# A change to a kernel

A Trainium2 kernel in raw Bass. Each change is traced through the code before it is run; then its result is given, and at the end why.

## The inputs

From the reference program:

~~~python
D_MODEL = 1024
BATCH = 1
SEQ = 256
DEPTH = 2
N_MIXERS = 2
N_DIFF = (DEPTH + 1) // 2
N_RET = DEPTH // 2
DA_HEADS = 8
DA_HEAD_DIM = 64
DA_V_DIM = 2 * DA_HEAD_DIM
Q_BLOCK = 128
RET_HEADS = 4
RET_DK = 256
RET_DV = 512
RET_CHUNK = 128
N_EXPERTS = 64
TOP_K = 8
N_GROUPS = 8
TOPK_GROUPS = 4
EXPERT_FF = 256
SHARED_FF = 256
ROUTED_SCALE = 2.5
DISPATCH_BLOCK = 128
EPS = 1e-6
kernel_name = "hybrid_diffattn_retnet_moe_adaln"
_drawn_inputs = setup_inputs
def setup_inputs(seed: int = 0) -> dict:
    key = jax.random.key(seed)
    ks = jax.random.split(key, 25)
    D, F, SF, E = D_MODEL, EXPERT_FF, SHARED_FF, N_EXPERTS
    nrm = lambda k, shape, s: jax.random.normal(k, shape, jnp.float32) * s
    gain = lambda k, shape: 1.0 + 0.02 * jax.random.normal(k, shape, jnp.float32)
    ret_in = 2 * RET_HEADS * RET_DK + 2 * RET_HEADS * RET_DV
    return {
        "x": nrm(ks[0], (BATCH, SEQ, D), 1.0),
        "c": nrm(ks[1], (BATCH, D), 1.0),
        "norm_mix": gain(ks[2], (DEPTH, D)),
        "norm_ffn": gain(ks[3], (DEPTH, D)),
        "ada_w": nrm(ks[4], (DEPTH, D, 6 * D), 0.5 * D ** -0.5),
        "ada_b": nrm(ks[5], (DEPTH, 6 * D), 0.02),
        "da_w_in": nrm(ks[6], (N_DIFF, D, 6 * DA_HEADS * DA_HEAD_DIM), D ** -0.5),
        "da_w_out": nrm(ks[7], (N_DIFF, DA_HEADS * DA_V_DIM, D), (DA_HEADS * DA_V_DIM) ** -0.5),
        "da_lq1": nrm(ks[8], (N_DIFF, DA_HEAD_DIM), 0.1),
        "da_lk1": nrm(ks[9], (N_DIFF, DA_HEAD_DIM), 0.1),
        "da_lq2": nrm(ks[10], (N_DIFF, DA_HEAD_DIM), 0.1),
        "da_lk2": nrm(ks[11], (N_DIFF, DA_HEAD_DIM), 0.1),
        "da_subln": gain(ks[12], (N_DIFF, DA_V_DIM)),
        "ret_w_in": nrm(ks[13], (N_RET, D, ret_in), D ** -0.5),
        "ret_w_out": nrm(ks[14], (N_RET, RET_HEADS * RET_DV, D), (RET_HEADS * RET_DV) ** -0.5),
        "ret_gn": gain(ks[15], (N_RET, RET_HEADS * RET_DV)),
        "router_w": nrm(ks[16], (DEPTH, D, E), D ** -0.5),
        "router_b": nrm(ks[17], (DEPTH, E), 0.01),
        "exp_w1": nrm(ks[18], (DEPTH, E, D, F), D ** -0.5),
        "exp_w3": nrm(ks[19], (DEPTH, E, D, F), D ** -0.5),
        "exp_w2": nrm(ks[20], (DEPTH, E, F, D), F ** -0.5),
        "sh_w1": nrm(ks[21], (DEPTH, D, SF), D ** -0.5),
        "sh_w3": nrm(ks[22], (DEPTH, D, SF), D ** -0.5),
        "sh_w2": nrm(ks[23], (DEPTH, SF, D), SF ** -0.5),
        "final_norm": gain(ks[24], (D,)),
    }
def setup_inputs(seed=0):
    import zlib
    import numpy as np
    out = dict(_drawn_inputs(seed))
    spreads = {}
    factors = {'da_lk1': 4.382, 'da_lq2': 4.776, 'ret_gn': 6.727, 'final_norm': 2.847}
    for name, (base, spread) in spreads.items():
        noise = np.random.default_rng([zlib.crc32(name.encode()), seed]).standard_normal(out[name].shape)
        drawn = base * np.exp(spread * noise) if base else spread * noise
        out[name] = __import__('jax').numpy.asarray(drawn.astype(out[name].dtype))
    for name, factor in factors.items():
        out[name] = (out[name] * factor).astype(out[name].dtype)
    return out
~~~

## The kernel

This version passes the check below. Parts that the changes do not touch are left out, as marked.

~~~python
import math
from contextlib import ExitStack
import concourse.bass as bass
# ... lines 4 to 9 stand in the diff
AX_X = mybir.AxisListType.X
P = 128
EPS = 1e-6
RING = 12
TW = 2048
SLOTS = 64
DA_HEADS, DA_DH = 8, 64
# ... lines 17 to 21 left out
AT_PROJ = [2, 5, 8, 11]
# ... lines 23 to 40 left out
def trunk(nc, x, c, norm_mix, norm_ffn, ada_w, ada_b, da_w_in, da_w_out, da_lq1, da_lk1, da_lq2, da_lk2,
          da_subln, ret_w_in, ret_w_out, ret_gn, router_w, router_b, exp_w1, exp_w3, exp_w2,
          sh_w1, sh_w3, sh_w2, final_norm, out):
    _, T, D = x.shape
    TC, KD = T // P, D // P
    E = router_w.shape[2]
    PAIRS = E // 2
    NH = D // 512
    LAM_INIT = 0.8 - 0.6 * math.exp(-0.3 * 0)
    DEPTH = 2
    DA_ITEMS = 2 * DA_HEADS
    order, MOE0 = plan_stream()
    where = {key: n for n, key in enumerate(order) if key[0] != "pad"}
    loads = [sum(1 for m in range(n % RING, n + 1, RING) if order[m][0] != "pad") for n in range(len(order))]
    assert all(MOE0[l] % 3 == 0 for l in range(DEPTH))
# ... lines 56 to 70 stand in the diff
        ident16 = sb("ident16", [P, P], BF16)
        dist = sb("dist", [P, T])
        slot_no = sb("slot_no", [P, SLOTS])
        pass_base = sb("pass_base", [P, 4, 4])
        before = sb("before", [P, GROUPS, GROUPS])
# ... lines 76 to 83 left out
        subs = sb("subs", [P, 1])
        gn = sb("gn", [P, 16])
        rw = sb("rw", [P, DEPTH, KD, E])
# ... lines 87 to 91 left out
        rs = sb("rs", [P, 16])
        banks = [ctx.enter_context(nc.psum_tensor(f"bank{i}", [P, 512], F32)) for i in range(8)]
        mod_dram = nc.dram_tensor("mod_dram", [DEPTH, 6, D], F32, kind="Internal").ap()
# ... lines 95 to 103 left out
        lprod = arena[:, 11520:11648].rearrange("p (i n) -> p i n", i=2)
        qT = arena[:, 0:2048].rearrange("p (k t) -> p k t", k=8)
# ... lines 106 to 119 stand in the diff
        xg = arena[:, 3072:4096].rearrange("p (k n) -> p k n", k=KD)
        y = arena[:, 4096:5632].bitcast(BF16).rearrange("p (r d) -> p r d", r=3)
# ... lines 122 to 153 left out
        c_in, consts_in, late_consts_in, x_in = sem("c_in"), sem("consts_in"), sem("late_consts_in"), sem("x_in")
        rows0_in, rowsA_in, rowsB_in = sem("rows0_in"), sem("rowsA_in"), sem("rowsB_in")
        pool_consts, pool_step = sem("pool_consts"), sem("pool_step")
        rows_zero = sem("rows_zero")
        c_silu, cb_ready = sem("c_silu"), sem("cb_ready")
        ada_done, bank_rows_read, rows_ready, row0_ready = (
# ... lines 160 to 173 stand in the diff
        decay_arg, decay_exp, decay_ready = sem("decay_arg"), sem("decay_exp"), sem("decay_ready")
        out_done, x_new = sem("out_done"), sem("x_new")
        part_hi, rest_ready, part_mid, parts_ready = (sem(n) for n in ("part_hi", "rest_ready", "part_mid", "parts_ready"))
        logits_done, scores_ready, chosen_ready, ranks_done, route_ready = (
            sem(n) for n in ("logits_done", "scores_ready", "chosen_ready", "ranks_done", "route_ready"))
        sh_up, sh_silu, sh_ready, sh_down = (sem(n) for n in ("sh_up", "sh_silu", "sh_ready", "sh_down"))
# ... lines 180 to 187 left out
        def tile_src(key):
            kind, l, i = key
# ... lines 190 to 195 left out
            if kind == "mix_out":
                w = (da_w_out if l == 0 else ret_w_out)[0]
                return w[i * 256:(i + 1) * 256, :].rearrange("(b p) n -> p b n", p=P)
# ... lines 199 to 211 stand in the diff
            def one(n):
                if n >= RING:
                    sp.wait_ge(tiles_used, n - RING + 1)
                sp.dma_start(tile_in(n) if order[n][0] != "mix_out" and order[n][0:3:2] != ("shared", 2) else tile_out(n),
                             tile_src(order[n])).then_inc(landed[n % RING], 16)
            at = 0
            for l in range(DEPTH):
# ... lines 219 to 231 left out
                at = MOE0[l] + 3 * E
        @block.gpsimd
        def _(pool):
            steps = [0]
            def step(ins):
                ins.then_inc(pool_step, 1)
                steps[0] += 1
                pool.wait_ge(pool_step, steps[0])
# ... lines 240 to 261 left out
            def store_rows(l, first, at, count):
                pool.wait_ge(rows_ready, at + count)
                for q in range(4):
                    pool.dma_start(mod_dram[l, first:first + count].rearrange("s (q n) -> q s n", q=4)[q:q + 1],
# ... lines 266 to 272 stand in the diff
                               ).then_inc(mod_T_in[2 * l + first // 3], 16)
            for hd in range(RET_HEADS):
                nc.gpsimd.iota(decay[:, hd, :], pattern=[[1, T]], base=0, channel_multiplier=-1,
                               allow_small_or_imprecise_dtypes=True).then_inc(decay_arg, 1)
            pool.wait_ge(decay_exp, RET_HEADS)
            for hd in range(RET_HEADS):
# ... lines 279 to 284 stand in the diff
            turn_mods(1, 0)
            turn_mods(0, 3)
            spread(0, 2, 4, gate_and_moe_mods)
            store_rows(1, 4, 8, 2)
            pool.wait_ge(rows_stored, 192)
            turn_mods(1, 3)
            pool.wait_ge(x_new, 2)
# ... lines 292 to 297 stand in the diff
                with pool.Fori(0, PAIRS) as q:
                    n = pool.value_load(npass[0:1, bass.ds(q, 1)], min_val=1, max_val=4)
                    with pool.Fori(0, n) as i:
# ... lines 301 to 307 left out
                        for j in range(2):
                            for tc in range(TC):
                                m = TC * j + tc
                                ins = nc.gpsimd.tensor_scalar(Pg[:, tc, SLOTS * j:SLOTS * (j + 1)], slot_no[:, :],
# ... lines 312 to 321 stand in the diff
            act.dma_start(X[:, :, :], x[0].rearrange("(c p) d -> p c d", p=P)).then_inc(x_in, 16)
            for i, v in enumerate((da_lq1, da_lk1, da_lq2, da_lk2)):
                act.dma_start(lvec[:, i, :], v.broadcast_to([P, DA_DH])).then_inc(consts_in, 16)
            act.dma_start(subg[:, :], da_subln.rearrange("a p -> p a"), allow_slow_non_contiguous=True).then_inc(consts_in, 16)
            act.wait_ge(rows_zero, 1)
# ... lines 327 to 334 left out
            norms = [0]
            def norm_stats():
# ... lines 337 to 345 left out
                nc.scalar.activation(rs[:, 0:TC], ss[:, 0:TC], ACT.Sqrt).then_inc(root, 1)
                norms[0] += 1
            def evict_hT():
                n = norms[0] - 1
                act.wait_ge(mod_T_in[n], 1 if n == 0 else 16)
                for m in (0, 2):
# ... lines 352 to 361 stand in the diff
                act.wait_ge(decay_arg, hd + 1)
                nc.scalar.activation(decay[:, hd, :], decay[:, hd, :], ACT.Exp, scale=log_g).then_inc(decay_exp, 1)
# ... lines 364 to 379 left out
            proj = [0]
            def evict_proj(dst, func=None):
                act.wait_ge(proj_done, proj[0] + 1)
                src = banks[3 + proj[0] % 4][:, :].rearrange("p (m t) -> p m t", m=2)
                if func is None:
                    nc.scalar.copy(dst, src).then_inc(proj_out, 1)
                else:
                    nc.scalar.activation(dst, src, func).then_inc(proj_out, 1)
                proj[0] += 1
                release(1)
            def mixer_out(l, tiles):
# ... lines 391 to 399 stand in the diff
                act.wait_ge(h_full, l + 1)
                nc.scalar.copy(parts[:, :, 0, :], h).then_inc(part_hi, 1)
                act.wait_ge(rest_ready, l + 1)
                nc.scalar.copy(parts[:, :, 1, :], h).then_inc(part_mid, 1)
                act.wait_ge(sh_up, l + 1)
# ... lines 405 to 412 left out
                with act.Fori(0, PAIRS) as q:
                    n = act.value_load(npass[0:1, bass.ds(q, 1)], min_val=1, max_val=4)
                    with act.Fori(0, n) as i:
# ... lines 416 to 425 left out
                        for hf in range(NH):
                            act.wait_ge(u[f"bank{hf}_read"], g + 2)
                            nc.scalar.copy(y[:, 1, 512 * hf:512 * hf + 512], y_rest[:, hf, :]).then_inc(u["y_mid"], 1)
                        act.reg_add(unit, unit, 1)
            def evict_aT(n):
                act.wait_ge(a_turned, n + 1)
# ... lines 432 to 438 stand in the diff
                elif i < 8:
# ... lines 440 to 448 stand in the diff
                act.dma_start(nrowA[32 * q:32 * q + 1, 0, :], norm_ffn[0:1, 256 * q:256 * (q + 1)]).then_inc(rowsA_in, 16)
            for n in range(2 * DA_HEADS):
                W = P * (1 + n % 2)
                if n >= 2 and n - 2 in AT_ITEM:
                    act.wait_ge(ada_done, 6 + AT_ITEM.index(n - 2) + 1)
# ... lines 454 to 460 left out
            evict_aT(2 * DA_HEADS - 1)
            for k, at in enumerate(AT_ITEM):
# ... lines 463 to 478 stand in the diff
                elif i < 8:
                    evict_proj(kT[:, 2 * (i - 4):2 * (i - 4) + 2, :])
                elif i < 16:
# ... lines 482 to 487 stand in the diff
                if n >= 1:
                    act.wait_ge(o_sumsq, n)
                nc.scalar.activation(ret_junk, banks[5 + n % 2][:, :], ACT.Square, accum_out=ss[:, n:n + 1]
                                     ).then_inc(o_sumsq, 1)
# ... lines 492 to 497 stand in the diff
            for tc in range(TC):
                act.wait_ge(h_ready, 2 * 4 + tc + 1)
# ... lines 500 to 502 left out
        def _(pe):
            def ada(l, s, bank):
                tiles = [where["ada", l, 4 * s + q] for q in range(4)]
# ... lines 506 to 512 left out
            norms = [0]
            def turn_h():
                pe.wait_ge(h_ready, TC * (norms[0] + 1))
                for m in range(4):
                    for kk in range(2):
                        for tc in range(TC):
                            ins = nc.tensor.transpose(
                                banks[m][:, T * kk + P * tc:T * kk + P * tc + P],
                                h[:, tc, :].rearrange("t (p k) -> t k p", k=KD)[:, 2 * m + kk, :], ident[:, :])
# ... lines 522 to 572 stand in the diff
                nc.tensor.matmul(banks[3][:, E:2 * E], ones[:, :], mb[:, 0, :], start=True, stop=False)
                nc.tensor.matmul(banks[3][:, E:2 * E], upper[:, :], mb[:, 1, :], start=False, stop=True)
                nc.tensor.matmul(banks[3][0:1, 2 * E:3 * E], ones[:, 0:1], mb[:, 0, :], start=True, stop=False)
# ... lines 576 to 579 left out
                w = tile_out(where["shared", l, 2])
                for tc in range(TC):
                    for hf in range(NH):
                        for b in range(2):
                            ins = nc.tensor.matmul(banks[4 + NH * tc + hf][:, :], shT[:, b, P * tc:P * tc + P],
                                                   w[:, b, 512 * hf:512 * hf + 512], start=(b == 0), stop=False,
                                                   skip_group_check=True)
                ins.then_inc(sh_down, 1)
                u = U[l]
                def combine(tc, last=False):
                    for hf in range(NH):
                        for r in range(3):
                            ins = nc.tensor.matmul(banks[4 + NH * tc + hf][:, :], S[:, P * tc:P * tc + P],
                                                   y[:, r, 512 * hf:512 * hf + 512], start=False, stop=(last and r == 2),
                                                   skip_group_check=True)
# ... lines 595 to 599 left out
                with pe.Fori(0, PAIRS // 2) as it:
# ... lines 601 to 607 stand in the diff
                        n = pe.value_load(npass[0:1, bass.ds(it * 2 + pair, 1)], min_val=1, max_val=4)
# ... lines 609 to 724 left out
            pe.wait_ge(o_normed, 1)
            pe.wait_ge(bank_rows_read, len(LATER))
            for m in range(4):
                for hh in range(2):
# ... lines 729 to 736 stand in the diff
            for i in range(24):
                project(1, i, token_major=(8 <= i < 16))
            pe.wait_ge(proj_out, 36)
            def ret_scores(hd):
                if hd >= 2:
                    pe.wait_ge(s_ready, DA_ITEMS + hd - 1)
                bank = banks[hd % 2]
# ... lines 744 to 749 left out
            def ret_attend(hd):
# ... lines 751 to 758 left out
                nc.tensor.matmul(banks[6][:, :], ret_s[:, T:T + P], v[1], start=False, stop=True).then_inc(pv_done, 1)
# ... lines 760 to 763 left out
                ret_attend(hd)
# ... lines 765 to 777 stand in the diff
            steps = [0]
            def step(ins):
                ins.then_inc(dve_step, 1)
                steps[0] += 1
                dve.wait_ge(dve_step, steps[0])
# ... lines 783 to 788 left out
            norms = [0]
            def norm_root(last=False):
# ... lines 791 to 795 left out
                if not last:
                    for tc in range(TC):
                        nc.vector.tensor_scalar(h[:, tc, :], X[:, tc, :], rs[:, tc:tc + 1], None, ALU.mult).then_inc(h_ready, 1)
                norms[0] += 1
            def evict_hT():
                n = norms[0] - 1
                dve.wait_ge(mod_T_in[n], 1 if n == 0 else 16)
                for m in (1, 3):
# ... lines 804 to 831 stand in the diff
                nc.vector.tensor_tensor(h, h, parts[:, :, 0, :], ALU.subtract).then_inc(rest_ready, 1)
                dve.wait_ge(rest_ready, l + 1)
                dve.wait_ge(part_mid, l + 1)
                nc.vector.tensor_tensor(parts[:, :, 2, :], h, parts[:, :, 1, :], ALU.subtract).then_inc(parts_ready, 1)
                dve.wait_ge(scores_ready, l + 1)
                dve.wait_ge(late_consts_in, 16 * 5)
# ... lines 838 to 873 left out
                step(nc.vector.tensor_tensor(wrest, weight, wparts[:, :, :, 0], ALU.subtract))
                step(nc.vector.tensor_copy(wparts[:, :, :, 1], wrest))
# ... lines 876 to 881 stand in the diff
                nc.vector.memset(y_rest[:, 1, 0:1], 0.0).then_inc(u["bank1_read"], 1)
                dve.wait_ge(sh_silu, l + 1)
                nc.vector.tensor_tensor(shT, sg.rearrange("p (b t) -> p b t", b=2),
                                        banks[1][:, :].rearrange("p (b t) -> p b t", b=2), ALU.mult).then_inc(sh_ready, 1)
# ... lines 886 to 944 left out
            def later_rows(k):
                l, sec = LATER[k]
                if k == 0:
                    dve.wait_ge(rowsB_in, 16 * 12)
                if k == 4:
                    dve.wait_ge(rowsA_in, 16 * 8)
                bias = browA[:, sec - 2, :] if l == 0 else browB[:, sec, :]
                dve.wait_ge(ada_done, 2 + k + 1)
                ins = nc.vector.tensor_tensor(mrow[:, k, :], banks[7 * (1 - k % 2)][:, 0:256], bias, ALU.add)
                ins.then_inc(bank_rows_read, 1)
                dve.wait_ge(bank_rows_read, k + 1)
                if sec % 3 == 1:
                    gain = nrowA[:, 0, :] if l == 0 else nrowB[:, sec // 3, :]
                    nc.vector.scalar_tensor_tensor(out=mrow[:, k, :], in0=mrow[:, k, :], scalar=1.0, in1=gain,
# ... lines 959 to 966 stand in the diff
                step(nc.vector.reciprocal(soft[:, 2, n, :], soft[:, 1, n, :]))
                step(nc.vector.tensor_tensor(soft[:, 2, n, 1:2], soft[:, 2, n, 1:2], nlam[:, :], ALU.mult))
# ... lines 969 to 1007 left out
            nc.vector.tensor_scalar(ss[:, :], ss[:, :], 1.0 / P, EPS, ALU.mult, ALU.add).then_inc(o_meansq, 1)
            dve.wait_ge(o_root, 1)
            step(nc.vector.reciprocal(rs[:, :], rs[:, :]))
# ... lines 1011 to 1022 stand in the diff
                if hd >= 1:
                    dve.wait_ge(pv_done, DA_ITEMS + 2 * hd)
                nc.vector.scalar_tensor_tensor(out=ret_s[:, 0:T], in0=banks[hd % 2][:, 0:T], scalar=RET_DK ** -0.5,
                                               in1=decay[:, hd, :], op0=ALU.mult, op1=ALU.mult)
                nc.vector.scalar_tensor_tensor(out=ret_s[:, T:T + P], in0=banks[hd % 2][:, T:T + P], scalar=RET_DK ** -0.5,
                                               in1=decay[:, hd, 0:P], op0=ALU.mult, op1=ALU.mult).then_inc(s_ready, 1)
            dve.wait_ge(o_sumsq, 2 * RET_HEADS)
            nc.vector.tensor_scalar(ss[:, 0:8], ss[:, 0:8], 1.0 / 512, EPS, ALU.mult, ALU.add).then_inc(o_meansq, 1)
            dve.wait_ge(o_root, 2)
            step(nc.vector.reciprocal(rs[:, 0:8], rs[:, 0:8]))
            dve.wait_ge(o_ready, DA_ITEMS + 2 * RET_HEADS)
            for n in range(2 * RET_HEADS):
                ins = nc.vector.tensor_scalar(ret_o[:, n % 2, n // 2, :], ret_o[:, n % 2, n // 2, :], rs[:, n:n + 1], None, ALU.mult)
# ... lines 1036 to 1051 stand in the diff
        "exp_w2", "sh_w1", "sh_w3", "sh_w2", "final_norm"]
_OUTS = [((1, 256, 1024), "float32")]
# ... lines 1054 to 1071 left out
~~~

## The check

Each version is built for the chip and then run in the instruction-level simulator with its race detector on. The run must end, and the outputs must be finite and agree with the reference within bounds. A version can fail by a data race, a semaphore race, a deadlock, NaN or inf, wrong values, a read of memory that it has not written, or a refusal by the build. The simulator fills memory that was never written with NaN and refuses most reads of bytes that still belong to an earlier tile.

## Change 1, to the kernel above

~~~diff
--- before.py
+++ after.py
@@ -4,6 +4,7 @@
 from concourse import mybir
 F32 = mybir.dt.float32
 BF16 = mybir.dt.bfloat16
+F32R = mybir.dt.float32r
 I32 = mybir.dt.int32
 ALU = mybir.AluOpType
 ACT = mybir.ActivationFunctionType
@@ -56,15 +57,22 @@
     with ExitStack() as ctx:
         def sb(name, shape, dt=F32):
             return ctx.enter_context(nc.sbuf_tensor(name, shape, dt))
+        def sb2(name, width):
+            with nc.sbuf_tensor(name + "_r", [P, width], F32R) as as_f32r:
+                pass
+            return sb(name, [P, width]), as_f32r
         def sem(name):
             return ctx.enter_context(nc.semaphore(name))
-        ring = sb("ring", [P, RING * TW])
+        ring, ring_r = zip(*(sb2(f"ring{i}", 3 * TW) for i in range(RING // 3)))
         X = sb("X", [P, TC, D])
-        HH = sb("HH", [P, 2 * TC * D])
+        HH, HH_r = sb2("HH", 2 * TC * D)
         h = HH[:, 0:TC * D].rearrange("p (c d) -> p c d", c=TC)
-        hT = HH[:, TC * D:].rearrange("p (k t) -> p k t", k=KD)
-        mods = sb("mods", [P, 6, D])
-        arena = sb("arena", [P, 12288])
+        hT_hi = HH_r[:, TC * D:].rearrange("p (k t) -> p k t", k=KD)
+        mods, mods_r = sb2("mods", 6 * D)
+        gains = mods[:, :].rearrange("p (s d) -> p s d", s=6)
+        hT_full = mods[:, 0:2 * D].rearrange("p (k t) -> p k t", k=KD)
+        hT_lo = mods_r[:, 0:2 * D].rearrange("p (k t) -> p k t", k=KD)
+        arena, arena_r = sb2("arena", 12288)
         ident = sb("ident", [P, P])
         upper = sb("upper", [P, P], BF16)
         ones = sb("ones", [P, P], BF16)
@@ -106,14 +114,24 @@
         kT = arena[:, 2048:4096].rearrange("p (k t) -> p k t", k=8)
         da_v = arena[:, 4096:6144].rearrange("p (c d) -> p c d", c=TC)
         da_o = arena[:, 6144:8192].rearrange("p (c h d) -> p c h d", c=TC, h=DA_HEADS)
-        da_oT = arena[:, 0:2048].rearrange("p (h t) -> p h t", h=DA_HEADS)
+        da_oT = arena_r[:, 0:2048]
         da_s = arena[:, 10240:11264].rearrange("p (b m k) -> p b m k", b=2, m=2)
         da_a = arena[:, 11264:11776].rearrange("p (b k) -> p b k", b=2)
         da_aT = arena[:, 11776:12288].rearrange("p (b k q) -> p b k q", b=2, k=2)
         ret_v = arena[:, 4096:8192].rearrange("p (c d) -> p c d", c=TC)
         ret_sg = arena[:, 8192:12288].rearrange("p (c t) -> p c t", c=16)
-        ret_yT = arena[:, 0:4096].rearrange("p (c t) -> p c t", c=16)
+        ret_yT = arena_r[:, 0:4096]
         ret_o = HH[:, :].rearrange("p (c h d) -> p c h d", c=TC, h=RET_HEADS)
+        oT_full_at = {0: arena[:, 2048:4096], 1: arena[:, 4096:8192]}
+        oT_lo = {0: arena_r[:, 2048:4096], 1: arena_r[:, 4096:8192]}
+        high = {("mix_in", 0): (arena_r[:, 10240:12288], arena_r[:, 6144:8192]),
+                ("mix_in", 1): (mods_r[:, 3 * D:5 * D], HH_r[:, 0:2 * D]),
+                ("mix_out", 0): (arena_r[:, 4096:6144], arena_r[:, 10240:12288]),
+                ("mix_out", 1): (mods_r[:, 3 * D:5 * D], arena_r[:, 8192:10240]),
+                ("shared", 0): (arena_r[:, 10240:12288], arena_r[:, 3072:5120]),
+                ("shared", 1): (arena_r[:, 10240:12288], arena_r[:, 3072:5120])}
+        rw_hi = arena_r[:, 8736:9248].rearrange("p (k e) -> p k e", k=KD)
+        rw_lo = arena_r[:, 9248:9760].rearrange("p (k e) -> p k e", k=KD)
         da_sq = arena[:, 2048:4096].rearrange("p (c h d) -> p c h d", c=TC, h=DA_HEADS)
         ret_junk = cb.rearrange("p k m -> p (k m)").bitcast(BF16)
         parts = arena[:, 0:3072].bitcast(BF16).rearrange("p (c r d) -> p c r d", c=TC, r=3)
@@ -160,14 +178,16 @@
             sem(n) for n in ("ada_done", "bank_rows_read", "rows_ready", "row0_ready"))
         mod_T_in = [sem(f"mod_T_in{n}") for n in range(4)]
         h_full = sem("h_full")
+        w_hi, w_lo, w_lo_pool, rw_split, oT_full, oT_hi, oT_split = (
+            sem(n) for n in ("w_hi", "w_lo", "w_lo_pool", "rw_split", "oT_full", "oT_hi", "oT_split"))
         rows0_turned, rows_stored = sem("rows0_turned"), sem("rows_stored")
         gate_and_moe_mods, last_gain = sem("gate_and_moe_mods"), sem("last_gain")
-        sumsq, meansq, root, h_ready, h_turned, hT_act, hT_dve = (
-            sem(n) for n in ("sumsq", "meansq", "root", "h_ready", "h_turned", "hT_act", "hT_dve"))
+        sumsq, meansq, root, h_ready, h_turned, hT_act, hT_dve, hT_rounded, hT_split = (
+            sem(n) for n in ("sumsq", "meansq", "root", "h_ready", "h_turned", "hT_act", "hT_dve", "hT_rounded", "hT_split"))
         proj_done, proj_out = sem("proj_done"), sem("proj_out")
         scored, s_ready, exp_done, a_ready, a_turned, aT_ready, pv_done, o_ready = (
             sem(n) for n in ("scored", "s_ready", "exp_done", "a_ready", "a_turned", "aT_ready", "pv_done", "o_ready"))
-        o_meansq, o_root, o_normed, o_turned, oT_ready = (
+        o_meansq, o_root, o_normed, o_turned, oT_unused = (
             sem(n) for n in ("o_meansq", "o_root", "o_normed", "o_turned", "oT_ready"))
         o_sumsq = sem("o_sumsq")
         lam_sums, lam_exp = sem("lam_sums"), sem("lam_exp")
@@ -199,13 +219,25 @@
             w = (sh_w1, sh_w3, sh_w2)[i][l]
             return w.rearrange("(p k) n -> p k n", k=KD) if i < 2 else w.rearrange("(p b) n -> p b n", b=2)
         def slot(n):
-            return ring[:, (n % RING) * TW:(n % RING + 1) * TW]
+            return ring[n % RING // 3][:, (n % 3) * TW:(n % 3 + 1) * TW]
+        def slot_r(n):
+            return ring_r[n % RING // 3][:, (n % 3) * TW:(n % 3 + 1) * TW]
         def tile_in(n):
             return slot(n).rearrange("p (k n) -> p k n", k=KD)
         def tile_out(n):
             return slot(n).rearrange("p (b n) -> p b n", b=2)
         def arrived(eng, n):
             eng.wait_ge(landed[n % RING], 16 * loads[n])
+        split = [("mix_in", 0, i) for i in range(12)] + [("mix_out", 0, i) for i in range(4)] + [("shared", 0, i) for i in range(2)]
+        split += [("mix_in", 1, i) for i in range(24)] + [("mix_out", 1, i) for i in range(8)] + [("shared", 1, i) for i in range(2)]
+        by_pool = [("shared", l, 1) for l in range(DEPTH)]
+        by_dve = [key for key in split if key not in by_pool]
+        def parts_of(key):
+            kind, l, i = key
+            hi, lo = high[kind, l][i % 2], slot_r(where[key])
+            if kind == "mix_out":
+                return [a.rearrange("p (b n) -> p b n", b=2) for a in (hi, lo)]
+            return [a.rearrange("p (k n) -> p k n", k=KD) for a in (hi, lo)]
         block = ctx.enter_context(nc.Block())
         @block.sync
         def _(sp):
@@ -266,7 +298,7 @@
                                    mrow[32 * q:32 * q + 1, at:at + count, :]).then_inc(rows_stored, 16)
             def spread(l, first, count, done):
                 for s in range(first, first + count):
-                    pool.dma_start(mods[:, s, :], mod_dram[l, s:s + 1, :].broadcast_to([P, D])).then_inc(done, 16)
+                    pool.dma_start(gains[:, s, :], mod_dram[l, s:s + 1, :].broadcast_to([P, D])).then_inc(done, 16)
             def turn_mods(l, first):
                 pool.dma_start(mod_T[:, l, first:first + 2, :],
                                mod_dram[l, first:first + 2].rearrange("s (p k) -> p s k", k=KD)
@@ -279,6 +311,8 @@
                 ins = nc.gpsimd.affine_select(out=decay[:, hd, :], in_=decay[:, hd, :], compare_op=ALU.is_ge, fill=0.0,
                                               base=0, pattern=[[1, T]], channel_multiplier=-1)
             ins.then_inc(decay_ready, 1)
+            pool.wait_ge(proj_done, 12)
+            nc.gpsimd.memset(HH[:, 2560:3840], 0.0).then_inc(rows_zero, 1)
             store_rows(1, 0, 0, 4)
             store_rows(0, 2, 4, 4)
             pool.wait_ge(rows_stored, 128)
@@ -292,6 +326,17 @@
             spread(1, 2, 1, gate_and_moe_mods)
             for l in range(DEPTH):
                 u = U[l]
+                pool.wait_ge(out_done, (4, 12)[l])
+                pool.wait_ge(late_consts_in, 16 * 5)
+                step(nc.gpsimd.tensor_copy(rw_hi, rw[:, l, :, :]))
+                nc.gpsimd.tensor_tensor(rw_lo, rw[:, l, :, :], rw_hi, ALU.subtract).then_inc(rw_split, 1)
+                key = by_pool[l]
+                pool.wait_ge(w_hi, split.index(key) + 1)
+                nc.gpsimd.tensor_tensor(slot_r(where[key]), slot(where[key]), high["shared", l][1], ALU.subtract).then_inc(w_lo_pool, 1)
+                if l == 1:
+                    pool.wait_ge(x_new, 6)
+                    pool.dma_start(gains[:, 2, :], final_norm.rearrange("(a d) -> a d", a=1).broadcast_to([P, D])
+                                   ).then_inc(last_gain, 16)
                 pool.wait_ge(route_ready, l + 1)
                 unit = pool.alloc_register(f"pool_unit{l}")
                 pool.reg_mov(unit, 0)
@@ -312,10 +357,8 @@
                                                               rk[:, m:m + 1], None, ALU.is_equal)
                         ins.then_inc(u["onehot_ready"], 1)
                 if l == 0:
-                    pool.wait_ge(x_new, 4)
+                    pool.wait_ge(out_done, 12)
                     spread(1, 3, 3, gate_and_moe_mods)
-                    pool.dma_start(mods[:, 0, :], final_norm.rearrange("(a d) -> a d", a=1).broadcast_to([P, D])
-                                   ).then_inc(last_gain, 16)
         @block.scalar
         def _(act):
             act.dma_start(cT[:, :], c.rearrange("o (p k) -> p (o k)", k=KD)).then_inc(c_in, 16)
@@ -352,10 +395,20 @@
                     act.wait_ge(h_turned, 4 * n + m + 1)
                     for kk in range(2):
                         k = 2 * m + kk
-                        ins = nc.scalar.activation(hT[:, k, :], banks[m][:, T * kk:T * kk + T], ACT.Identity,
+                        ins = nc.scalar.activation(hT_full[:, k, :], banks[m][:, T * kk:T * kk + T], ACT.Identity,
                                                    scale=mod_T[:, n // 2, 3 * (n % 2) + 1, k:k + 1],
                                                    bias=mod_T[:, n // 2, 3 * (n % 2), k:k + 1])
                     ins.then_inc(hT_act, 1)
+                for m in range(4):
+                    if m % 2 == 0:
+                        act.wait_ge(hT_act, 2 * n + m // 2 + 1)
+                    else:
+                        act.wait_ge(hT_dve, 2 * n + m // 2 + 1)
+                    nc.scalar.copy(hT_hi[:, 2 * m:2 * m + 2, :], hT_full[:, 2 * m:2 * m + 2, :]).then_inc(hT_rounded, 1)
+            def round_w(*key):
+                if key in split:
+                    arrived(act, where[key])
+                    nc.scalar.copy(high[key[0:2]][key[2] % 2], slot(where[key])).then_inc(w_hi, 1)
             norm_stats()
             for hd in range(RET_HEADS):
                 log_g = math.log1p(-(2.0 ** (-5.0 - hd)))
@@ -391,9 +444,12 @@
                 for i in range(tiles):
                     act.wait_ge(out_done, (0 if l == 0 else 4) + i + 1)
                     release(1)
+                    round_w("mix_out", l, i + 2)
             def moe(l):
+                round_w("shared", l, 0)
                 norm_stats()
                 evict_hT()
+                round_w("shared", l, 1)
                 act.wait_ge(logits_done, l + 1)
                 nc.scalar.activation(score, banks[2][:, 0:TC * E].rearrange("p (c e) -> p c e", c=TC), ACT.Sigmoid
                                      ).then_inc(scores_ready, 1)
@@ -432,7 +488,9 @@
                 W = P * (1 + n % 2)
                 nc.scalar.copy(da_aT[:, n % 2, 0:1 + n % 2, :], banks[5 + n % 2][:, 0:W].rearrange("p (b q) -> p b q", q=P)
                                ).then_inc(aT_ready, 1)
+            round_w("mix_in", 0, 0)
             evict_hT()
+            round_w("mix_in", 0, 1)
             for i in range(12):
                 if i < 4:
                     evict_proj(qT[:, 2 * i:2 * i + 2, :])
@@ -440,9 +498,11 @@
                     evict_proj(kT[:, 2 * (i - 4):2 * (i - 4) + 2, :])
                 else:
                     evict_proj(da_v[:, :, 256 * (i - 8):256 * (i - 7)])
+                round_w("mix_in", 0, i + 2)
                 if i in AT_PROJ:
                     act.wait_ge(ada_done, 2 + AT_PROJ.index(i) + 1)
                     release(4)
+            act.wait_ge(rows_zero, 3)
             for q in range(4):
                 act.dma_start(browA[32 * q:32 * q + 1, :, :],
                               ada_b[0:1].rearrange("a (s q n) -> q a s n", s=6, q=4)[q, :, 2:6]).then_inc(rowsA_in, 16)
@@ -463,16 +523,24 @@
                 if at >= DA_ITEMS - 2:
                     act.wait_ge(ada_done, 6 + k + 1)
                     release(4)
+            act.wait_ge(pv_done, DA_ITEMS)
+            round_w("mix_out", 0, 0)
             act.wait_ge(o_meansq, 1)
             nc.scalar.activation(rs[:, :], ss[:, :], ACT.Sqrt).then_inc(o_root, 1)
+            round_w("mix_out", 0, 1)
             for m in range(4):
                 act.wait_ge(o_turned, m + 1)
-                nc.scalar.activation(da_oT[:, 2 * m:2 * m + 2, :], banks[m][:, :].rearrange("p (k t) -> p k t", k=2),
-                                     ACT.Copy, scale=subs[:, 0:1]).then_inc(oT_ready, 1)
+                nc.scalar.activation(oT_full_at[0][:, 512 * m:512 * m + 512], banks[m][:, :], ACT.Copy, scale=subs[:, 0:1]
+                                     ).then_inc(oT_full, 1)
+            for m in range(4):
+                act.wait_ge(oT_full, m + 1)
+                nc.scalar.copy(da_oT[:, 512 * m:512 * m + 512], oT_full_at[0][:, 512 * m:512 * m + 512]).then_inc(oT_hi, 1)
             mixer_out(0, 4)
             moe(0)
+            round_w("mix_in", 1, 0)
             norm_stats()
             evict_hT()
+            round_w("mix_in", 1, 1)
             for i in range(24):
                 if i < 4:
                     evict_proj(qT[:, 2 * i:2 * i + 2, :])
@@ -482,6 +550,7 @@
                     evict_proj(ret_v[:, :, 256 * (i - 8):256 * (i - 7)])
                 else:
                     evict_proj(ret_sg[:, 2 * (i - 16):2 * (i - 16) + 2, :], ACT.Silu)
+                round_w("mix_in", 1, i + 2)
             for n in range(2 * RET_HEADS):
                 hd, qb = n // 2, n % 2
                 act.wait_ge(pv_done, DA_ITEMS + n + 1)
@@ -492,6 +561,12 @@
                 nc.scalar.copy(ret_o[:, qb, hd, :], banks[5 + n % 2][:, :]).then_inc(o_ready, 1)
             act.wait_ge(o_meansq, 2)
             nc.scalar.activation(rs[:, 0:8], ss[:, 0:8], ACT.Sqrt).then_inc(o_root, 1)
+            round_w("mix_out", 1, 0)
+            for g in range(4):
+                act.wait_ge(oT_full, 4 + 4 * (g + 1))
+                nc.scalar.copy(ret_yT[:, 1024 * g:1024 * g + 1024], oT_full_at[1][:, 1024 * g:1024 * g + 1024]).then_inc(oT_hi, 1)
+                if g == 1:
+                    round_w("mix_out", 1, 1)
             mixer_out(1, 8)
             moe(1)
             norm_stats()
@@ -522,51 +597,62 @@
                     ins.then_inc(h_turned, 1)
                 norms[0] += 1
             def hT_there():
-                pe.wait_ge(hT_act, 2 * norms[0])
-                pe.wait_ge(hT_dve, 2 * norms[0])
+                pe.wait_ge(hT_split, 4 * norms[0])
+            def product(out, a, b, first, last):
+                for i, (x1, x2) in enumerate(((0, 0), (0, 1), (1, 0))):
+                    ins = nc.tensor.matmul(out, a[x1], b[x2], start=(first and i == 0), stop=(last and i == 2),
+                                           skip_group_check=True)
+                return ins
+            def w_there(*key):
+                if key in by_dve:
+                    pe.wait_ge(w_lo, by_dve.index(key) + 1)
+                else:
+                    pe.wait_ge(w_lo_pool, by_pool.index(key) + 1)
+            hTs = (hT_hi, hT_lo)
             proj = [0]
             def project(l, i, token_major):
-                n = where["mix_in", l, i]
-                arrived(pe, n)
+                w_there("mix_in", l, i)
                 if proj[0] >= 4:
                     pe.wait_ge(proj_out, proj[0] - 3)
-                bank, w = banks[3 + proj[0] % 4], tile_in(n)
+                bank, ws = banks[3 + proj[0] % 4], parts_of(("mix_in", l, i))
                 for m in range(2):
                     for k in range(KD):
-                        tokens, columns = hT[:, k, P * m:P * m + P], w[:, k, P * m:P * m + P]
-                        a, b = (tokens, w[:, k, :]) if token_major else (columns, hT[:, k, :])
-                        ins = nc.tensor.matmul(bank[:, 256 * m:256 * m + 256], a, b, start=(k == 0), stop=(k == KD - 1))
+                        if token_major:
+                            a, b = [x[:, k, P * m:P * m + P] for x in hTs], [w[:, k, :] for w in ws]
+                        else:
+                            a, b = [w[:, k, P * m:P * m + P] for w in ws], [x[:, k, :] for x in hTs]
+                        ins = product(bank[:, 256 * m:256 * m + 256], a, b, k == 0, k == KD - 1)
                 ins.then_inc(proj_done, 1)
                 proj[0] += 1
             def mix_out(l, tiles, src):
                 for i in range(tiles):
-                    arrived(pe, where["mix_out", l, i])
-                    w = tile_out(where["mix_out", l, i])
-                    if l == 1:
-                        pe.wait_ge(oT_ready, 4 + 2 * (i + 1))
+                    w_there("mix_out", l, i)
+                    ws = parts_of(("mix_out", l, i))
+                    pe.wait_ge(oT_split, (i + 1 if l == 0 else 4 + i // 2 + 1))
                     for b in range(2):
                         for tc in range(TC):
                             for hf in range(NH):
-                                ins = nc.tensor.matmul(banks[4 + NH * tc + hf][:, :], src[:, 2 * i + b, P * tc:P * tc + P],
-                                                       w[:, b, 512 * hf:512 * hf + 512], start=(i == 0 and b == 0),
-                                                       stop=(i == tiles - 1 and b == 1), skip_group_check=True)
+                                at = T * (2 * i + b) + P * tc
+                                ins = product(banks[4 + NH * tc + hf][:, :], [x[:, at:at + P] for x in src],
+                                              [w[:, b, 512 * hf:512 * hf + 512] for w in ws], i == 0 and b == 0,
+                                              i == tiles - 1 and b == 1)
                     ins.then_inc(out_done, 1)
             def moe(l):
                 turn_h()
                 hT_there()
-                pe.wait_ge(late_consts_in, 16 * 5)
+                pe.wait_ge(rw_split, l + 1)
                 for tc in range(TC):
                     for k in range(KD):
-                        ins = nc.tensor.matmul(banks[2][:, E * tc:E * tc + E], hT[:, k, P * tc:P * tc + P], rw[:, l, k, :],
-                                               start=(k == 0), stop=(k == KD - 1))
+                        ins = product(banks[2][:, E * tc:E * tc + E], [x[:, k, P * tc:P * tc + P] for x in hTs],
+                                      [rw_hi[:, k, :], rw_lo[:, k, :]], k == 0, k == KD - 1)
                 ins.then_inc(logits_done, 1)
                 for i in range(2):
-                    arrived(pe, where["shared", l, i])
-                    w = tile_in(where["shared", l, i]).rearrange("p k (m b) -> p k b m", b=2)
+                    w_there("shared", l, i)
+                    ws = [w.rearrange("p k (m b) -> p k b m", b=2) for w in parts_of(("shared", l, i))]
                     for b in range(2):
                         for k in range(KD):
-                            ins = nc.tensor.matmul(banks[i][:, 256 * b:256 * b + 256], w[:, k, b, :], hT[:, k, :],
-                                                   start=(k == 0), stop=(k == KD - 1))
+                            ins = product(banks[i][:, 256 * b:256 * b + 256], [w[:, k, b, :] for w in ws],
+                                          [x[:, k, :] for x in hTs], k == 0, k == KD - 1)
                 ins.then_inc(sh_up, 1)
                 pe.wait_ge(chosen_ready, l + 1)
                 nc.tensor.matmul(banks[3][:, 0:E], upper[:, :], mb[:, 0, :], start=True, stop=True)
@@ -601,7 +687,7 @@
                     for pair in range(2):
                         t0 = MOE0[l] + 6 * pair
                         s0 = [(t0 + 3 * j) % RING for j in range(2)]
-                        w13 = [ring[:, s0[j] * TW:(s0[j] + 2) * TW].rearrange("p (w k n) -> p k w n", w=2, k=KD) for j in range(2)]
+                        w13 = [ring[s0[j] // 3][:, 0:2 * TW].rearrange("p (w k n) -> p k w n", w=2, k=KD) for j in range(2)]
                         w2 = [tile_out(t0 + 3 * j + 2) for j in range(2)]
                         def arrived_now(t):
                             pe.wait_ge(landed[(t0 + t) % RING], it * 16 + 16 * loads[t0 + t])
@@ -729,8 +815,7 @@
                     for tc in range(TC):
                         ins = nc.tensor.transpose(banks[m][:, T * hh + P * tc:T * hh + P * tc + P], da_o[:, tc, 2 * m + hh, :], ident[:, :])
                 ins.then_inc(o_turned, 1)
-            pe.wait_ge(oT_ready, 4)
-            mix_out(0, 4, da_oT)
+            mix_out(0, 4, (da_oT, oT_lo[0]))
             moe(0)
             turn_h()
             hT_there()
@@ -765,13 +850,13 @@
             pe.wait_ge(o_normed, 2)
             for ch in range(16):
                 if ch >= 8:
-                    pe.wait_ge(oT_ready, 4 + 2 * (ch // 2) - 6)
+                    pe.wait_ge(oT_full, 4 + 2 * (ch // 2) - 6)
                 for tc in range(TC):
                     ins = nc.tensor.transpose(banks[(ch // 2) % 4][:, T * (ch % 2) + P * tc:T * (ch % 2) + P * tc + P],
                                               ret_o[:, tc, ch // 4, P * (ch % 4):P * (ch % 4) + P], ident[:, :])
                 if ch % 2:
                     ins.then_inc(o_turned, 1)
-            mix_out(1, 8, ret_yT)
+            mix_out(1, 8, (ret_yT, oT_lo[1]))
             moe(1)
         @block.vector
         def _(dve):
@@ -804,28 +889,37 @@
                     dve.wait_ge(h_turned, 4 * n + m + 1)
                     for kk in range(2):
                         k = 2 * m + kk
-                        ins = nc.vector.tensor_scalar(hT[:, k, :], banks[m][:, T * kk:T * kk + T],
+                        ins = nc.vector.tensor_scalar(hT_full[:, k, :], banks[m][:, T * kk:T * kk + T],
                                                       mod_T[:, n // 2, 3 * (n % 2) + 1, k:k + 1],
                                                       mod_T[:, n // 2, 3 * (n % 2), k:k + 1], ALU.mult, ALU.add)
                     ins.then_inc(hT_dve, 1)
+                for m in range(4):
+                    dve.wait_ge(hT_rounded, 4 * n + m + 1)
+                    nc.vector.tensor_tensor(hT_lo[:, 2 * m:2 * m + 2, :], hT_full[:, 2 * m:2 * m + 2, :],
+                                            hT_hi[:, 2 * m:2 * m + 2, :], ALU.subtract).then_inc(hT_split, 1)
+            def low_part(*key):
+                dve.wait_ge(w_hi, split.index(key) + 1)
+                nc.vector.tensor_tensor(slot_r(where[key]), slot(where[key]),
+                                        high[key[0:2]][key[2] % 2], ALU.subtract).then_inc(w_lo, 1)
             def update_x(gate, done, at):
                 for tc in range(TC):
                     dve.wait_ge(done, at[tc])
                     for hf in range(NH):
                         ins = nc.vector.tensor_tensor(h[:, tc, 512 * hf:512 * hf + 512], banks[4 + NH * tc + hf][:, :],
-                                                      mods[:, gate, 512 * hf:512 * hf + 512], ALU.mult)
+                                                      gains[:, gate, 512 * hf:512 * hf + 512], ALU.mult)
                     step(ins)
                     ins = nc.vector.tensor_tensor(X[:, tc, :], X[:, tc, :], h[:, tc, :], ALU.add).then_inc(x_new, 1)
             def moe(l):
                 norm_root()
                 evict_hT()
+                low_part("shared", l, 0)
                 dve.wait_ge(h_turned, 4 * norms[0])
                 dve.wait_ge(gate_and_moe_mods, 64 if l == 0 else 128)
                 for tc in range(TC):
-                    ins = nc.vector.tensor_tensor(h[:, tc, :], h[:, tc, :], mods[:, 4, :], ALU.mult)
+                    ins = nc.vector.tensor_tensor(h[:, tc, :], h[:, tc, :], gains[:, 4, :], ALU.mult)
                 step(ins)
                 for tc in range(TC):
-                    ins = nc.vector.tensor_tensor(h[:, tc, :], h[:, tc, :], mods[:, 3, :], ALU.add)
+                    ins = nc.vector.tensor_tensor(h[:, tc, :], h[:, tc, :], gains[:, 3, :], ALU.add)
                 ins.then_inc(h_full, 1)
                 dve.wait_ge(h_full, l + 1)
                 dve.wait_ge(part_hi, l + 1)
@@ -876,6 +970,7 @@
                 nc.vector.tensor_tensor(wparts[:, :, :, 2], wrest, wparts[:, :, :, 1], ALU.subtract)
                 u = U[l]
                 nc.vector.memset(S, 0.0).then_inc(u["S_ready"], 1)
+                dve.wait_ge(sh_up, l + 1)
                 nc.vector.memset(y, 0.0).then_inc(u["y_ready"], 1)
                 nc.vector.memset(w_slot, 0.0).then_inc(u["S_turned"], 1)
                 nc.vector.memset(y_rest[:, 0, 0:1], 0.0).then_inc(u["bank0_read"], 1)
@@ -959,8 +1054,11 @@
                                                    op0=ALU.add, op1=ALU.mult).then_inc(rows_ready, 1)
                 else:
                     dve.sem_inc(rows_ready, 1)
-            for k in range(4):
-                later_rows(k)
+            for i in range(12):
+                low_part("mix_in", 0, i)
+                if i - 1 in AT_PROJ:
+                    later_rows(AT_PROJ.index(i - 1))
+            later_rows(3)
             def finish_a(n):
                 W = P * (1 + n % 2)
                 dve.wait_ge(exp_done, 2 * n + 2)
@@ -1011,12 +1109,22 @@
             o2 = da_o.rearrange("p c h d -> p (c h) d")
             nc.vector.tensor_tensor(o2, o2, rs[:, :].unsqueeze(2).to_broadcast([P, 2 * DA_HEADS, P]), ALU.mult
                                     ).then_inc(o_normed, 1)
+            low_part("mix_out", 0, 0)
+            low_part("mix_out", 0, 1)
+            for m in range(4):
+                dve.wait_ge(oT_hi, m + 1)
+                nc.vector.tensor_tensor(oT_lo[0][:, 512 * m:512 * m + 512], oT_full_at[0][:, 512 * m:512 * m + 512],
+                                        da_oT[:, 512 * m:512 * m + 512], ALU.subtract).then_inc(oT_split, 1)
+            low_part("mix_out", 0, 2)
+            low_part("mix_out", 0, 3)
             dve.wait_ge(rows_stored, 192)
             dve.wait_ge(gate_and_moe_mods, 64)
             update_x(2, out_done, (4, 4))
             moe(0)
             norm_root()
             evict_hT()
+            for i in range(24):
+                low_part("mix_in", 1, i)
             dve.wait_ge(decay_ready, 1)
             for hd in range(RET_HEADS):
                 dve.wait_ge(scored, DA_ITEMS + hd + 1)
@@ -1036,16 +1144,27 @@
             ins.then_inc(o_normed, 1)
             for ch in range(16):
                 dve.wait_ge(o_turned, 4 + ch // 2 + 1)
-                nc.vector.scalar_tensor_tensor(out=ret_yT[:, ch, :], in0=banks[(ch // 2) % 4][:, T * (ch % 2):T * (ch % 2) + T],
+                nc.vector.scalar_tensor_tensor(out=oT_full_at[1][:, T * ch:T * ch + T],
+                                               in0=banks[(ch // 2) % 4][:, T * (ch % 2):T * (ch % 2) + T],
                                                scalar=gn[:, ch:ch + 1], in1=ret_sg[:, ch, :], op0=ALU.mult, op1=ALU.mult
-                                               ).then_inc(oT_ready, 1)
-            dve.wait_ge(gate_and_moe_mods, 128)
+                                               ).then_inc(oT_full, 1)
+                if ch % 4 == 3:
+                    g = ch // 4
+                    if g == 0:
+                        low_part("mix_out", 1, 0)
+                    dve.wait_ge(oT_hi, 4 + g + 1)
+                    nc.vector.tensor_tensor(oT_lo[1][:, 1024 * g:1024 * g + 1024],
+                                            oT_full_at[1][:, 1024 * g:1024 * g + 1024], ret_yT[:, 1024 * g:1024 * g + 1024],
+                                            ALU.subtract).then_inc(oT_split, 1)
+            for i in range(1, 8):
+                low_part("mix_out", 1, i)
+            dve.wait_ge(gate_and_moe_mods, 80)
             update_x(2, out_done, (12, 12))
             moe(1)
             norm_root(last=True)
             dve.wait_ge(last_gain, 16)
             for tc in range(TC):
-                nc.vector.scalar_tensor_tensor(out=h[:, tc, :], in0=X[:, tc, :], scalar=rs[:, tc:tc + 1], in1=mods[:, 0, :],
+                nc.vector.scalar_tensor_tensor(out=h[:, tc, :], in0=X[:, tc, :], scalar=rs[:, tc:tc + 1], in1=gains[:, 2, :],
                                                op0=ALU.mult, op1=ALU.mult).then_inc(h_ready, 1)
 _INS = ["x", "c", "norm_mix", "norm_ffn", "ada_w", "ada_b", "da_w_in", "da_w_out", "da_lq1", "da_lk1", "da_lq2",
         "da_lk2", "da_subln", "ret_w_in", "ret_w_out", "ret_gn", "router_w", "router_b", "exp_w1", "exp_w3",
~~~

### Trace

1. Hunks in order.
   - F32R is added. `sb2` opens and closes an F32R tensor, then opens an F32 one, for ring (four pieces), HH, mods and arena.
   - `hT_hi` lies in HH[2048:4096]; `hT_full` and `hT_lo` share mods[0:2048]. New views: `da_oT`, `ret_yT`, `oT_full_at`, `oT_lo`, `high`, `rw_hi`, `rw_lo`.
   - New semaphores: `w_hi`, `w_lo`, `w_lo_pool`, `rw_split`, `oT_full`, `oT_hi`, `oT_split`, `hT_rounded`, `hT_split`.
   - New helpers: slot views, `split` and `parts_of`.
   - Pool: a memset of HH[2560:3840], the router split, the low part of shared tile 1, and moved DMAs for the gains and the final norm.
   - Activation: `round_w` and the hT and oT rounding. PE: `product` with three matmuls and new waits. Vector: `low_part`, the hT and oT splits, one `sh_up` wait, and a wait of 80.

2. Space. Ring: 4 × 3 × 2048 × 4 = 98304 bytes, as before. HH, mods and arena keep their widths. The first tensor of `sb2` is closed before the second opens, so the pair is meant to share bytes and the total does not grow.

3. Ring indices. `slot(n)` takes piece n%12//3 at (n%3)·2048. For n=11 this is piece 3, offset 4096; for n=12, piece 0, offset 0. Because 12 is a multiple of 3, n%3 agrees with (n%12)%3. Experts read `ring[s0[j] // 3][:, 0:2 * TW]`; the assert on `MOE0` makes s0 a multiple of 3, so offset 0 is right.

4. Weight split. `round_w` waits for landing, writes high[i%2] and increments `w_hi`. Activation's order is mix_in 0 and 1, i+2 after each eviction, then mix_out 0 to 3, shared 0 and 1, then layer 1: exactly `split`. Is high[0] overwritten under PE at i=0? `round_w("mix_in", 0, 2)` follows `evict_proj`, which waited for `proj_done` 1. The last trip, i+2=13, is not in `split`. For mix_out, `out_done` i+1 plays the same part. The low part goes in place over the slot after `w_hi`, PE waits for `w_lo`, and the slot is released after PE. `by_dve` skips shared 1, and Vector never calls `low_part` for it, so the indices agree.

5. Deadlock around `later_rows`. Vector runs low 0 to 3, then row 0, which needs `ada_done` 3. PE reaches that ada after project 2, which needs only `w_lo` 3. Activation at i=2 rounds tile 4 before releasing four ada tiles. With three mix tiles and four ada tiles between, tile 4 would sit about 8 places past the first mix_in tile, inside a ring of 12. `plan_stream` is left out, so its exact order cannot be counted. Rows 1, 2 and 3 fall after low 6, 9 and 11, consistent with projects 5, 8 and 11.

6. hT. Activation fills k for m=0,2 and Vector for m=1,3. The rounding waits on `hT_act` 2n+m//2+1 or `hT_dve` likewise. Vector subtracts after `hT_rounded` 4n+m+1, in place over `hT_full`. PE waits for `hT_split` 4·norms, which implies every bank eviction, so the router write to bank 2 is ordered. Old readers of mods[0:2048] are earlier PE matmuls, which complete before the next `h_turned`.

7. Rows memset. Does Pool zero HH[2560:3840] under PE? It waits for `proj_done` 12. Activation waits for `rows_zero` 3 before loading rows A; the earlier increments are in omitted lines, though a wait of 1 on it was already present. The memset stands before `store_rows(1, 0, 0, 4)`, and nothing that projects layer 0 depends on that store in the printed lines.

8. Layer 0 highs: arena 10240:12288 and 6144:8192. `lprod` lies at 11520:11648 and is overwritten by tile 0. Is the lambda work finished? The semaphores `lam_sums` and `lam_exp` tie Vector to Activation, but their place is left out. Attention buffers in that range come after the projections on PE's queue. mix_out 0 uses 4096:6144 after `pv_done` 16, and 10240:12288 after `o_meansq` 1, when the da_s, da_a and da_aT readers are done.

9. Layer 1 highs. mix_in tile 0 takes mods[3072:5120] (gains 3 and 4), last read before `h_full`, for which Activation waited. Tile 1 takes h; `evict_hT` waited for `hT_dve` 2n+2, hence for the last transpose of h. mix_out tile 1 takes arena 8192:10240, that is `ret_sg` chunks 0 to 7. At g=1 Activation has waited for `oT_full` 12 = 4+8, so those eight chunks are consumed. That closes exactly.

10. oT. Layer 0 tile i reads columns 512i to 512i+511 and waits for `oT_split` i+1. Layer 1 tile i waits for 4+i//2+1: tile 1 ends at column 1023 in group 0, tile 7 ends at 4095 in group 3. PE's bank reuse at ch=8 waits for `oT_full` 6, meaning chunks 0 and 1. Vector at g=0 waits for w_hi of mix_out tile 0 and for `oT_hi` 5; Activation supplies both before g=1. No cycle.

11. Gains. Counts are 64, 80, then 128. Layer 1 shift, scale and gate now load after `out_done` 12, after the last read of mods[3072:5120] as a weight. The dropped `x_new` 4 is implied through Vector's layer-1 work, `w_lo` and PE. The layer-1 mixer needs only gain 2, so 80 cannot wait on the later DMAs. The final norm overwrites gain 2 after `x_new` 6 = 2+2+2, past its last read.

12. MoE overlap. Shared high 1 is 3072:5120, over xg and y; `sh_up` now precedes the y memset. The splitting of `rw` waits for `out_done` 4 or 12 and for the late constants, so the wait removed from PE moves there. Other tenants of 8736:9760 and 10240:12288 in the MoE are left out.

13. Operands. Both matmul sides are F32R and are written through F32R views. `product` starts only on the first term of k=0; groups in one bank run one after another, and the Trainium skill's PSUM page says a first matmul clears bits, not data, over the bank, so finished halves stand. The dropped term is low times low, so accuracy stays near fp32. Pool touches only SBUF, as that page requires.

14. Weighing. No fault follows from the printed lines. The riskiest new access is mix_out tile 1 over `ret_sg`, closed by `act.wait_ge(oT_full, 4 + 4 * (g + 1))`. What remains open is omitted overlap in the arena, chiefly `lprod` and the MoE scratch, where a race would show first. The forecast is a pass.

Verdict before the run: it passes the check (chance of passing: 71 in 100).

### Result

The version failed with a semaphore race.

~~~text
SemaphoreRace: Pool (I-545) increments semaphore 143:gate_and_moe_mods from 80 to 96 and is not ordered after DVE (I-6048)'s wait for it >= 80, which can be met by Pool (I-479) (incremented it to 80) and also by this update: on hardware the wait may pass after either.
~~~

## Trying a fix

The message says Vector's wait for `gate_and_moe_mods` >= 80 is unordered with Pool's increment from 80 to 96. The count is 64 after `spread(0, 2, 4, ...)`, 80 after `spread(1, 2, 1, ...)`, and 96, 112 and 128 after `spread(1, 3, 3, ...)`. Change 1 lowered Vector's wait from 128 to 80 and put the last spread behind `out_done` 12. PE reaches 12 without Vector's wait at 80, so the increment is not ordered after that wait. Pool also never waits for its gain-2 DMA to complete. Counting on to 96 is safe once Pool has seen 80, the increments that Vector counts. A wait at the last spread supplies this for all three DMAs. The wait for 64 needs none: Pool's `x_new` 2 follows Vector's first such wait.

~~~diff
--- before.py
+++ after.py
@@ -359,4 +359,5 @@
                 if l == 0:
                     pool.wait_ge(out_done, 12)
+                    pool.wait_ge(gate_and_moe_mods, 80)
                     spread(1, 3, 3, gate_and_moe_mods)
         @block.scalar
~~~

Pool now issues the DMAs that count to 96, 112 and 128 only after the first 80 have landed, so Vector's wait for 80 can be met only by the gain-2 load it counts. That load was issued before the MoE loop and needs nothing later, so no cycle arises. No count or address changes. The remaining risk is a second fault hidden behind this one, in the arena overlaps or in accuracy. Chance of passing: 82 in 100.

The patched version passed the check.

The run confirms that ordering Pool's last three DMAs on `gate_and_moe_mods` after the count of 80 removes the semaphore race, and that no second fault shows in the check; the patched version was not run on a chip. The patch cures the fault. It keeps the whole change and gives up only Pool's freedom to issue those DMAs before the gain-2 load lands. A wait directly after `spread(1, 2, 1, gate_and_moe_mods)` would give the same order, untested.

## Why change 1 failed

The rule decides the case: an increment that a wait did not count, and that could help meet the wait in place of one it counted, must be ordered after that wait, or after the increments that the wait counted. The message names an increment ordered after neither. In the earlier kernel Vector waited for the full total, 128, which no subset of the DMAs could meet.

A chip is exposed too: the Trainium skill's DMA page says that early engine completions of a later DMA can fill the count. `update_x(2, ...)` could then read a partly landed gain 2. The long gap between the two DMAs makes that unlikely; not run.

The trace in hindsight. Step 11 went wrong. It set down "Counts are 64, 80, then 128" and concluded "80 cannot wait on the later DMAs". That tests only for a deadlock. The opposite question, whether the later DMAs can satisfy the wait for 80, was never asked; the count was taken to identify the DMA.

Two orders had to be looked for. `pool.wait_ge(out_done, 12)` needs Vector's last mix_out `low_part` but not Vector's later wait, and no printed Pool line waited for the gain-2 load to land. Step 11 noted that the later loads come after `out_done` 12, and did not compare that point with Vector's wait. The fall from 128, a total, to 80, an intermediate value, was visible in the diff.

Step 14's "No fault follows from the printed lines" is therefore false, and its ranking looked at arena overlaps instead. The patched version passed with the arena views unchanged. The other counts recheck: `x_new` 6 is 2 + 2 + 2, and PE's wait at `ch` 8 is 4 + 8 − 6 = 6.

To carry over. When a wait on a shared semaphore names a count below its final total, as it does here once the change has lowered it, check that every later increment of it is ordered after that wait or after the increments that the wait counts, besides checking that the count can be reached.
